# A change to a kernel

A Trainium2 kernel in Tile for eight cores. Each change is traced through the code before it is run; then its result is given, and at the end why.

## The inputs

From the reference program:

~~~python
D_MODEL = 1024
BATCH = 1
SEQ = 512
DEPTH = 1
CHUNK = 64
N_MIXERS = 2
N_GDN_LAYERS = (DEPTH + N_MIXERS - 1) // N_MIXERS
N_SB_LAYERS = DEPTH // N_MIXERS
GDN_HEAD_DIM = 128
GDN_QK_HEADS = D_MODEL // GDN_HEAD_DIM
GDN_V_HEADS = 2 * GDN_QK_HEADS
GDN_KEY_DIM = GDN_QK_HEADS * GDN_HEAD_DIM
GDN_VAL_DIM = GDN_V_HEADS * GDN_HEAD_DIM
GDN_CONV_DIM = 2 * GDN_KEY_DIM + GDN_VAL_DIM
GDN_IN_DIM = GDN_CONV_DIM + GDN_VAL_DIM + 2 * GDN_V_HEADS
CONV_WIDTH = 4
SB_HEAD_DIM = 64
SB_HEADS = D_MODEL // SB_HEAD_DIM
Q_BLOCK = 128
FFN_HIDDEN = -(-(8 * D_MODEL) // (3 * 256)) * 256
EPS = 1e-6
kernel_name = "hybrid_gdn_stickbreaking_trunk"
_drawn_inputs = setup_float32
def setup_float32(seed: int = 0) -> dict:
    key = jax.random.key(0)
    ks = jax.random.split(key, 20)
    nrm = jax.random.normal
    f32 = jnp.float32
    x = nrm(ks[0], (BATCH, SEQ, D_MODEL), f32)
    gdn_w_in = nrm(ks[1], (N_GDN_LAYERS, D_MODEL, GDN_IN_DIM), f32) * D_MODEL ** -0.5
    gdn_conv_w = nrm(ks[2], (N_GDN_LAYERS, GDN_CONV_DIM, CONV_WIDTH), f32) * CONV_WIDTH ** -0.5
    gdn_a_log = jnp.log(jax.random.uniform(ks[3], (N_GDN_LAYERS, GDN_V_HEADS), f32, 1.0, 16.0))
    dt = jnp.exp(jax.random.uniform(ks[4], (N_GDN_LAYERS, GDN_V_HEADS), f32,
                                    math.log(1e-3), math.log(1e-1)))
    gdn_dt_bias = dt + jnp.log(-jnp.expm1(-dt))
    gdn_norm_w = 1.0 + 0.02 * nrm(ks[5], (N_GDN_LAYERS, GDN_HEAD_DIM), f32)
    gdn_w_out = nrm(ks[6], (N_GDN_LAYERS, GDN_VAL_DIM, D_MODEL), f32) * GDN_VAL_DIM ** -0.5
    sb_w_qkv = nrm(ks[7], (N_SB_LAYERS, D_MODEL, 3 * D_MODEL), f32) * D_MODEL ** -0.5
    sb_w_o = nrm(ks[8], (N_SB_LAYERS, D_MODEL, D_MODEL), f32) * D_MODEL ** -0.5
    mix_norm_w = 1.0 + 0.02 * nrm(ks[9], (DEPTH, D_MODEL), f32)
    ffn_norm_w = 1.0 + 0.02 * nrm(ks[10], (DEPTH, D_MODEL), f32)
    ffn_w_gate = nrm(ks[11], (DEPTH, D_MODEL, FFN_HIDDEN), f32) * D_MODEL ** -0.5
    ffn_w_up = nrm(ks[12], (DEPTH, D_MODEL, FFN_HIDDEN), f32) * D_MODEL ** -0.5
    ffn_w_down = nrm(ks[13], (DEPTH, FFN_HIDDEN, D_MODEL), f32) * FFN_HIDDEN ** -0.5
    final_norm_w = 1.0 + 0.02 * nrm(ks[14], (D_MODEL,), f32)
    return {"x": x, "gdn_w_in": gdn_w_in, "gdn_conv_w": gdn_conv_w, "gdn_a_log": gdn_a_log,
            "gdn_dt_bias": gdn_dt_bias, "gdn_norm_w": gdn_norm_w, "gdn_w_out": gdn_w_out,
            "sb_w_qkv": sb_w_qkv, "sb_w_o": sb_w_o, "mix_norm_w": mix_norm_w,
            "ffn_norm_w": ffn_norm_w, "ffn_w_gate": ffn_w_gate, "ffn_w_up": ffn_w_up,
            "ffn_w_down": ffn_w_down, "final_norm_w": final_norm_w}
def setup_float32(seed=0):
    import zlib
    import numpy as np
    out = dict(_drawn_inputs(seed))
    spreads = {}
    factors = {'gdn_norm_w': 4.45, 'mix_norm_w': 2.993, 'ffn_norm_w': 4.415, 'final_norm_w': 2.871}
    for name, (base, spread) in spreads.items():
        noise = np.random.default_rng([zlib.crc32(name.encode()), seed]).standard_normal(out[name].shape)
        drawn = base * np.exp(spread * noise) if base else spread * noise
        out[name] = __import__('jax').numpy.asarray(drawn.astype(out[name].dtype))
    for name, factor in factors.items():
        out[name] = (out[name] * factor).astype(out[name].dtype)
    return out
def setup_inputs():
    return {k: jnp.asarray(v).astype(jnp.bfloat16) for k, v in setup_float32(0).items()}
~~~

## The kernel

This version passes the check below. Parts that the changes do not touch are left out, as marked.

~~~python
from concourse import mybir, masks
import concourse.bass as bass
from concourse.kernels.custom_comms import mesh
AF = mybir.ActivationFunctionType
ALU = mybir.AluOpType
BF = mybir.dt.bfloat16
F32 = mybir.dt.float32
G8 = [list(range(8))]
EPS = 1e-6
ALL = ("core_a", "core_b", "hbm")
def input_shard_spec():
    return {
        "ffn_w_gate": (None, None, ALL),
        "ffn_w_up": (None, None, ALL),
        "ffn_w_down": (None, ALL, None),
    }
def bc(ap, axis, n):
    a = ap.unsqueeze(axis)
    shp = list(a.shape)
    shp[axis] = n
    return a.broadcast_to(shp)
def kernel(tc, ins, outs):
    nc = tc.nc
    V, S, P, T = nc.vector, nc.scalar, nc.gpsimd, nc.tensor
    x = ins["x"][0]
    w_in = ins["gdn_w_in"][0].rearrange("(k p) n -> p k n", p=128)
    with tc.sbuf_pool(name="sb", bufs=1) as sb, tc.psum_pool(name="ps", bufs=8) as pp:
        def tl(shape, dt, name, tag=None):
            if tag:
                return sb.tile(shape, dt, name=name, tag=tag)
            return sb.tile(shape, dt, name=name)
        def bank(name, dt=F32, shape=None, tag="t"):
            return pp.tile(shape or [128, 512], dt, name=name, tag=tag, bufs={"t": 4, "f": 3, "s": 1}[tag])
# ... lines 34 to 36 left out
        for n in range(4):
            nc.sync.dma_start(xt[n][:], x[n * 128 : (n + 1) * 128, :])
        nc.scalar.dma_start(mxn[:], ins["mix_norm_w"][0].rearrange("(k p) -> k p", p=128))
        pid = nc.sync.partition_id()
        wk = tl([128, 8, 128], BF, "wk", "wk")
        wq = tl([128, 8, 128], BF, "wq", "wq")
        wv = tl([128, 8, 256], BF, "wv", "wv")
        wz = tl([128, 8, 256], BF, "wz", "wz")
        wba = tl([128, 8, 4], BF, "wba")
        cw = tl([128, 4, 4], BF, "cw")
        dt_b = tl([128, 2], BF, "dt_b")
        al_b = tl([128, 2], BF, "al_b")
        cv = ins["gdn_conv_w"][0]
        nc.sync.dma_start(wk[:], w_in[:, :, bass.ds(pid * 128 + 1024, 128)])
        nc.sync.dma_start(cw[:, 1, :], cv[bass.ds(pid * 128 + 1024, 128), :])
        nc.sync.dma_start(wba[:, :, 0:2], w_in[:, :, bass.ds(pid * 2 + 6144, 2)])
        nc.sync.dma_start(wba[:, :, 2:4], w_in[:, :, bass.ds(pid * 2 + 6160, 2)])
        nc.sync.dma_start(dt_b[:], ins["gdn_dt_bias"][0:1, bass.ds(pid * 2, 2)].partition_broadcast(128))
        nc.sync.dma_start(al_b[:], ins["gdn_a_log"][0:1, bass.ds(pid * 2, 2)].partition_broadcast(128))
        nc.sync.dma_start(wv[:], w_in[:, :, bass.ds(pid * 256 + 2048, 256)])
        nc.sync.dma_start(cw[:, 2:4, :], cv[bass.ds(pid * 256 + 2048, 256), :].rearrange("(v p) j -> p v j", p=128))
        nc.sync.dma_start(wq[:], w_in[:, :, bass.ds(pid * 128, 128)])
        nc.sync.dma_start(cw[:, 0, :], cv[bass.ds(pid * 128, 128), :])
        nc.sync.dma_start(wz[:], w_in[:, :, bass.ds(pid * 256 + 4096, 256)])
        nc.sync.dma_start(nrm[0:8, :], ins["ffn_norm_w"][0].rearrange("(k p) -> k p", p=128))
        nc.sync.dma_start(nrm[8:16, :], ins["final_norm_w"].rearrange("(k p) -> k p", p=128))
        nc.sync.dma_start(nrm[16:17, :], ins["gdn_norm_w"][0:1, :])
        xo = tl([64, 1024], BF, "xo")
        nc.sync.dma_start(xo[:], x[bass.ds(pid * 64, 64), :])
        wo = tl([128, 16, 1024], BF, "wo")
        for i in range(4):
            nc.sync.dma_start(wo[:, 4 * i : 4 * i + 4, :], ins["gdn_w_out"][0, 512 * i : 512 * i + 512, :].rearrange("(k p) n -> p k n", p=128))
        wg = tl([128, 8, 352], BF, "wg")
        wu = tl([128, 8, 352], BF, "wu")
        wd = tl([128, 3, 1024], BF, "wd")
        nc.sync.dma_start(wg[:], ins["ffn_w_gate"][0].rearrange("(k p) n -> p k n", p=128))
        nc.sync.dma_start(wu[:], ins["ffn_w_up"][0].rearrange("(k p) n -> p k n", p=128))
        nc.sync.dma_start(wd[:, 0:2, :], ins["ffn_w_down"][0, 0:256, :].rearrange("(k p) n -> p k n", p=128))
        nc.sync.dma_start(wd[0:96, 2, :], ins["ffn_w_down"][0, 256:352, :])
        HS = [slice(0, 64), slice(64, 128)]
        E = mybir.EngineType
        v42 = lambda t: t.rearrange("p (n h) -> p n h", h=2)
        idb = tl([128, 128], BF, "idb")
# ... lines 80 to 88 left out
        ones = tl([128, 128], BF, "ones")
# ... lines 90 to 95 left out
        pj = tl([128, 4, 515], BF, "pj")
        rb = tl([128, 512], F32, "rb")
        psm = bank("psm", tag="s")
        pba = psm[:, 0:16].rearrange("p (n c) -> p n c", c=4)
        pst = psm[:, 32:64]
        def mkdg(eng, g):
            eng.tensor_tensor(dg[:, g], bc(idb[:], 1, 4), bc(cw[:, g, :], 2, 128), ALU.mult)
        def proj(gi, w, tag="f"):
            p = bank("pproj", tag=tag)
            for k in range(8):
                T.matmul(p[:], w[:, k, :], hT[:, k, :], start=(k == 0), stop=(k == 7))
            V.tensor_tensor(pj[:, gi, 3:515], p[:], rb[:], ALU.mult)
        def dummy(n):
            for _ in range(n):
                T.matmul(pwarm[:], warm[:, 0:128], warm[:], start=True, stop=True)
        b16 = tl([128, 128], BF, "b16")
        b32 = tl([128, 128], BF, "b32")
        def blockdiag(b, n):
            nb_ = 128 // n
            P.memset(b[:], 1.0)
            v = b[:].rearrange("p (a f) -> p a f", f=n)
            P.affine_select(out=v, in_=v, compare_op=ALU.is_ge, fill=0.0, base=0, pattern=[[-n, nb_], [0, n]], channel_multiplier=1)
            P.affine_select(out=v, in_=v, compare_op=ALU.is_ge, fill=0.0, base=n - 1, pattern=[[n, nb_], [0, n]], channel_multiplier=-1)
        with tc.manual_schedule(engines={E.PE, E.Activation, E.DVE, E.Pool}):
# ... lines 120 to 140 left out
            def xtr(n):
                for k in range(8):
                    T.transpose(pt[n // 2, k // 4][:, k % 4, (n % 2) * 128 : (n % 2) * 128 + 128], xt[n][:, k * 128 : (k + 1) * 128], idb[:])
            def xsq(n):
                junk = sb.tile([128, 1024], BF, name="junk", bufs=1)
                S.activation(junk[:], xt[n][:], AF.Square, scale=1.0 / 32, accum_out=ssx[:, n : n + 1])
            def xr(a, b):
                P.tensor_scalar(ssx[:, a:b], ssx[:, a:b], EPS, None, ALU.add)
                P.tensor_tensor(rx[:, a:b], ssx[:, a:b], mhalf[:, a:b], ALU.pow)
            def xev(eng, hf, k):
                cs = slice(hf * 256, hf * 256 + 256)
                src = pt[hf, k // 4][:, k % 4, :]
                if eng is S:
                    S.activation(hT[:, k, cs], src, AF.Copy, scale=nw[:, 20 + k : 21 + k])
                else:
                    V.tensor_scalar(hT[:, k, cs], src, nw[:, 20 + k : 21 + k], None, ALU.mult)
            xtr(0)
            T.transpose(pnw[:, 20:28], mxn[:], idb[0:8, 0:8])
            junk0 = tl([128, 1024], BF, "junk0")
            V.scalar_tensor_tensor(junk0[:], xt[0][:], 1.0 / 1024, xt[0][:], ALU.mult, ALU.mult, accum_out=ssx[:, 0:1])
            V.tensor_copy(nw[:, 20:28], pnw[:, 20:28])
            xtr(1)
            P.tensor_tensor(Lb[:], BDb[:], Ub[:], ALU.subtract)
            P.memset(mi[:], 0.0)
            P.memset(ms[:], 0.0)
            for hs in HS:
                P.affine_select(out=ms[hs], in_=ms[hs], compare_op=ALU.is_gt, fill=-30000.0, base=0, pattern=[[-1, 64]], channel_multiplier=1)
            for k in range(8):
                xev(V, 0, k)
            xsq(1)
            xtr(2)
            xtr(3)
            xsq(2)
            for hs in HS:
                P.affine_select(out=mi[hs], in_=mi[hs], compare_op=ALU.is_ge, fill=-30000.0, base=0, pattern=[[1, 64]], channel_multiplier=-1)
            xr(0, 3)
            for k in range(4):
                xev(V, 1, k)
            xsq(3)
            xr(3, 4)
            for hs in HS:
                P.tensor_copy(L64[hs], Lb[hs, hs])
            for k in range(4, 8):
                xev(S, 1, k)
            V.tensor_copy(rxh[:], rx[:])
            V.tensor_tensor(rxl[:], rx[:], rxh[:], ALU.subtract)
            mkdg(V, 1)
            for hs in HS:
                P.tensor_copy(U64[hs], Ub[hs, hs])
            P.memset(halfb[:], 0.0)
            P.memset(halfb[0:64, 0, :], 1.0)
# ... lines 192 to 195 left out
            def kproj(hf, ks):
                cs = slice(hf * 256, hf * 256 + 256)
                for k in ks:
                    T.matmul(pk_[:, cs], wk[:, k, :], hT[:, k, cs], start=(k == 0), stop=(k == 7))
            def baproj(hf):
                for n in (2 * hf, 2 * hf + 1):
                    for k in range(8):
                        T.matmul(pba[:, n, :], hT[:, k, n * 128 : (n + 1) * 128], wba[:, k, :], start=(k == 0), stop=(k == 7))
            def rbmm(ns):
                for n in ns:
                    T.matmul(prb[:, n * 128 : (n + 1) * 128], rxh[:, n : n + 1].broadcast_to([128, 128]), idb[:], start=True, stop=False)
                    T.matmul(prb[:, n * 128 : (n + 1) * 128], rxl[:, n : n + 1].broadcast_to([128, 128]), idb[:], start=False, stop=True)
# ... lines 208 to 238 left out
            lb = tl([128, 2, 8], BF, "lb")
            V.scalar_tensor_tensor(v42(gb[:]), v42(sp[:, 0:8]), -1.0, bc(eA[:], 1, 4), ALU.mult, ALU.mult)
            gL = tl([128, 8, 64], BF, "gL")
            gU = tl([128, 8, 64], BF, "gU")
            st = tl([128, 7, 8], F32, "st")
            V.tensor_scalar(st[:, 5], sp[:, 8:16], -1.0, None, ALU.mult)
            V.tensor_scalar(lb[:, 0], sp[:, 8:16], -1.0, None, ALU.mult)
            V.tensor_tensor(lb[:, 1], st[:, 5], lb[:, 0], ALU.subtract)
            V.tensor_tensor(gL[:], bc(L64[:], 1, 8), bc(gb[:], 2, 64), ALU.mult)
            P.tensor_tensor(gU[:], bc(U64[:], 1, 8), bc(gb[:], 2, 64), ALU.mult)
            V.scalar_tensor_tensor(v42(g[:]), v42(sp[:, 0:8]), -1.0, bc(eA[:], 1, 4), ALU.mult, ALU.mult)
            V.tensor_tensor(gl[:], g[:], gb[:], ALU.subtract)
            blockdiag(b16, 16)
            blockdiag(b32, 32)
            pck = bank("pck")
            kth = tl([128, 512], F32, "kth")
            kT = tl([128, 512], BF, "kT")
            sqk = tl([128, 512], BF, "sqk")
            c0, c1 = slice(0, 256), slice(256, 512)
            bv = [bank("pv0"), None]
            def vproj(h, ks):
                for k in ks:
                    T.matmul(bv[h][:], wv[:, k, 128 * h : 128 * h + 128], hT[:, k, :], start=(k == 0), stop=(k == 7))
            for hf in range(2):
                cs = slice(hf * 256, hf * 256 + 256)
                for j in range(4):
                    T.matmul(pck[:, cs], dg[:, 1, j, :], pj[:, 1, hf * 256 + j : hf * 256 + j + 256], start=(j == 0), stop=(j == 3))
            for i in range(2):
                T.matmul(pEs[:], idb[:], bc(lb[:, i], 2, 64), start=False, stop=False)
            vproj(0, range(0, 2))
            T.matmul(pEs[:], Ub[:], gL[:], start=False, stop=True)
# ... lines 270 to 292 left out
            for n in range(4):
                for c in range(2):
                    ks = kT[:, n * 128 + c * 64 : n * 128 + c * 64 + 64]
                    T.matmul(pKK[HS[c], n, :], ks, ks, start=True, stop=True)
            for n in range(4):
                T.matmul(psk[:, n : n + 1], sqk[:, n * 128 : (n + 1) * 128], ones[:, 0:1], start=True, stop=True)
            pkr = bank("pkr", BF, [128, 4, 128])
            for n in range(4):
                T.transpose(pkr[:, n, :], kT[:, n * 128 : (n + 1) * 128], idb[:])
            bv[1] = bank("pv1", tag="f")
            vproj(1, range(0, 5))
            Esv = Es[:].rearrange("p (n h) j -> p n h j", h=2)
            V.tensor_scalar(rk2[:], psk[:], -1.0, -4 * EPS, ALU.mult, ALU.add)
            V.reciprocal(rk2[:], rk2[:])
            def mkN(i):
                for n in (2 * i, 2 * i + 1):
                    V.scalar_tensor_tensor(Ns[i][:, 2 * (n % 2) : 2 * (n % 2) + 2, :], bc(pKK[:, n, :], 1, 2), rk2[:, n : n + 1], Esv[:, n], ALU.mult, ALU.mult)
            mkN(0)
            mkN(1)
            Ei = tl([128, 4, 2, 64], BF, "Ei")
            kr = tl([128, 4, 128], BF, "kr")
            id64 = tl([128, 64], BF, "id64")
            m16 = tl([128, 64], BF, "m16")
            m32 = tl([128, 64], BF, "m32")
            m64 = tl([128, 64], BF, "m64")
            exb = tl([128, 7, 8], BF, "exb")
            nbg = tl([128, 8], BF, "nbg")
            qraw = tl([128, 512], F32, "qraw")
            vraw = [tl([128, 512], F32, f"vraw{h}") for h in range(2)]
            S.activation(vraw[0][:], bv[0][:], AF.Copy)
            S.activation(kr[:], pkr[:], AF.Copy)
            S.activation(Ei[:].rearrange("p n h j -> p (n h) j"), pEi[:], AF.Exp)
            S.activation(ex[:].rearrange("p a b -> p (a b)"), st[:].rearrange("p a b -> p (a b)"), AF.Exp)
            S.preload_act_table_set("silu_and_others")
            V.tensor_copy(exb[:].rearrange("p a b -> p (a b)"), ex[:].rearrange("p a b -> p (a b)"))
            V.tensor_tensor(v42(nbg[:]), v42(ex[:, 6]), bc(rk2[:], 2, 2), ALU.mult)
            mplus = tl([128, 4], F32, "mplus")
            P.memset(mplus[:], 0.5)
            for hs in HS:
                P.tensor_copy(m16[hs], b16[hs, hs])
                P.tensor_copy(id64[hs], idb[hs, hs])
                P.tensor_tensor(m32[hs], b32[hs, hs], b16[hs, hs], ALU.subtract)
                P.tensor_tensor(m64[hs], ones[hs, hs], b32[hs, hs], ALU.subtract)
            mkdg(P, 2)
            mkdg(P, 3)
            def mm(out, lhsT, rhs, start=True, stop=True):
                for m in range(4):
                    for c in range(2):
                        T.matmul(out[HS[c], m, :], lhsT[HS[c], m, :], rhs[HS[c], m, :], start=start, stop=(start or m == 3))
            def pb(name, dt=F32):
                return bank(name, dt, [128, 4, 64])
            D = [dict(N=Ns[i]) for i in range(2)]
            kd = tl([128, 8, 128], BF, "kd")
            kbn = tl([128, 8, 128], BF, "kbn")
            def tstep(name, f, eng, add=None):
                def run():
                    ps_ = []
                    for i in range(2):
                        p = pb("p" + name)
                        f(p, D[i])
                        ps_.append(p)
                    for i in range(2):
                        t = tl([128, 4, 64], BF, f"{name}_{i}")
                        if add == "I":
                            V.tensor_tensor(t[:], ps_[i][:], bc(id64[:], 1, 4), ALU.add)
                        elif add:
                            V.tensor_tensor(t[:], ps_[i][:], D[i][add][:], ALU.add)
                        elif eng[i] == "S":
                            S.activation(t[:], ps_[i][:], AF.Copy)
                        else:
                            V.tensor_copy(t[:], ps_[i][:])
                        D[i][name] = t
                return run
            def first():
                ps_ = []
                for i in range(2):
# ... lines 369 to 371 left out
                    for m in range(4):
                        for c in range(2):
                            T.transpose(pNT[HS[c], m, :], Ns[i][HS[c], m, :], idb[HS[c], HS[c]])
                    for nm in ("N16", "T1", "N16T", "NT", "B32T", "B64T"):
                        d[nm] = tl([128, 4, 64], BF, f"{nm}_{i}")
                    V.tensor_tensor(d["N16"][:], Ns[i][:], bc(m16[:], 1, 4), ALU.mult)
                    V.tensor_tensor(d["N16T"][:], pNT[:], bc(m16[:], 1, 4), ALU.mult)
                for i in range(2):
                    S.activation(D[i]["NT"][:], ps_[i][:], AF.Copy)
                for i in range(2):
                    d = D[i]
                    V.tensor_tensor(d["T1"][:], d["N16"][:], bc(id64[:], 1, 4), ALU.add)
                for i in range(2):
                    P.tensor_tensor(D[i]["B32T"][:], D[i]["NT"][:], bc(m32[:], 1, 4), ALU.mult)
            def pool2(h):
                P.tensor_tensor(pj[:, 2 + h, 3:515], vraw[h][:], rb[:], ALU.mult)
            def pool3():
                for i in range(2):
                    P.tensor_tensor(D[i]["B64T"][:], D[i]["NT"][:], bc(m64[:], 1, 4), ALU.mult)
                P.tensor_scalar(rk[:], rk2[:], -1.0, None, ALU.mult)
                P.tensor_tensor(rk[:], rk[:], mplus[:], ALU.pow)
            def e_q():
                S.activation(qraw[:], bq[0][:], AF.Copy)
                mkdg(P, 0)
                P.tensor_tensor(pj[:, 0, 3:515], qraw[:], rb[:], ALU.mult)
            bq = []
            def u_q(ks):
                def f():
                    if not bq:
                        bq.append(bank("pq", tag="f"))
                    for k in ks:
                        T.matmul(bq[0][:], wq[:, k, :], hT[:, k, :], start=(k == 0), stop=(k == 7))
                return f
            def e_kd(m):
                S.activation(kd[:, m, :], kr[:, m // 2, :], AF.Copy, scale=ex[:, 4, m : m + 1])
            W1 = tl([128, 8, 128], BF, "W1")
            W2 = tl([128, 8, 64], BF, "W2")
            GT = tl([128, 8, 128], BF, "GT")
            BT = tl([128, 8, 64], BF, "BT")
            def mmw(p, lhsT, rhs, i, start=True):
                for m in range(4):
                    for c in range(2):
                        T.matmul(p[HS[c], m, :], lhsT[HS[c], m, :], rhs[HS[c], 4 * i + m, :], start=start, stop=(start or m == 3))
            def w1(i):
                p = bank("pW1", F32, [128, 4, 128])
                mmw(p, D[i]["T5"], kd, i)
                S.activation(W1[:, 4 * i : 4 * i + 2, :], p[:, 0:2], AF.Copy)
                V.tensor_copy(W1[:, 4 * i + 2 : 4 * i + 4, :], p[:, 2:4])
            def w2(i):
                p = pb("pW2")
                mmw(p, D[i]["T5"], ATf, i)
                S.activation(W2[:, 4 * i : 4 * i + 4, :], p[:], AF.Copy)
            def gt(i):
                p = bank("pGT", F32, [128, 4, 128])
                T.matmul(p[:], idb[:], W1[:, 4 * i : 4 * i + 4, :], start=True, stop=False)
                mmw(p, D[i]["X2"], W1, i, start=False)
                S.activation(GT[:, 4 * i : 4 * i + 2, :], p[:, 0:2], AF.Copy)
                V.tensor_copy(GT[:, 4 * i + 2 : 4 * i + 4, :], p[:, 2:4])
            def bt(i):
                p = pb("pBT")
                mmw(p, D[i]["X2"], W2, i)
                V.tensor_tensor(BT[:, 4 * i : 4 * i + 4, :], p[:], W2[:, 4 * i : 4 * i + 4, :], ALU.add)
            crit = [
                first,
                tstep("P2", lambda p, d: mm(p, d["N16T"], d["N16"]), "VS"),
                tstep("P2T", lambda p, d: mm(p, d["N16"], d["N16T"]), "SV"),
                tstep("P4", lambda p, d: mm(p, d["P2T"], d["P2"]), "VS"),
                tstep("P4T", lambda p, d: mm(p, d["P2"], d["P2T"]), "SV"),
                tstep("T2", lambda p, d: mm(p, d["P2T"], d["T1"]), "V", "T1"),
                tstep("P8T", lambda p, d: mm(p, d["P4"], d["P4T"]), "V", "I"),
                tstep("T3", lambda p, d: mm(p, d["P4T"], d["T2"]), "V", "T2"),
                tstep("T4", lambda p, d: mm(p, d["P8T"], d["T3"]), "VS"),
                tstep("T4T", lambda p, d: mm(p, d["T3"], d["P8T"]), "SV"),
                tstep("X", lambda p, d: mm(p, d["B32T"], d["T4"]), "VS"),
                tstep("T5", lambda p, d: mm(p, d["T4T"], d["X"]), "V", "T4"),
                tstep("X2", lambda p, d: mm(p, d["B64T"], d["T5"]), "VS"),
            ]
            dE = tl([128, 8, 64], BF, "dE")
            qT = tl([128, 512], BF, "qT")
            qr = tl([128, 4, 128], BF, "qr")
            AT = tl([128, 4, 2, 64], BF, "AT")
            ATf = AT[:].rearrange("p n h j -> p (n h) j")
            sqq = tl([128, 512], BF, "sqq")
            s2 = tl([128, 4], F32, "s2")
            sq = tl([128, 4], F32, "sq")
# ... lines 457 to 460 left out
            B = {}
            def u_qconv():
                B["pcq"] = p = bank("pcq", tag="f")
                for j in range(4):
                    T.matmul(p[:], dg[:, 0, j, :], pj[:, 0, j : j + 512], start=(j == 0), stop=(j == 3))
            def e_qconv():
                S.activation(qT[:], B["pcq"][:], AF.Silu)
            def u_qk():
                B["pQK"] = p = bank("pQK", F32, [128, 4, 64], "f")
                for n in range(4):
                    for c in range(2):
                        cs = slice(n * 128 + c * 64, n * 128 + c * 64 + 64)
                        T.matmul(p[HS[c], n, :], kT[:, cs], qT[:, cs], start=True, stop=True)
                B["pqr"] = p = bank("pqr", BF, [128, 4, 128], "f")
                for n in range(4):
                    T.transpose(p[:, n, :], qT[:, n * 128 : (n + 1) * 128], idb[:])
            qk_s = tl([128, 4, 64], BF, "qk_s")
            def e_qk():
                S.activation(qk_s[:], B["pQK"][:], AF.Copy)
                S.activation(qr[:], B["pqr"][:], AF.Copy)
                P.tensor_tensor(sqq[:], qT[:], qT[:], ALU.mult)
                P.tensor_tensor(AT[:], bc(qk_s[:], 2, 2), Ei[:], ALU.mult)
            def u_psq():
                for n in range(4):
                    T.matmul(psm[:, 128 + n : 129 + n], sqq[:, n * 128 : (n + 1) * 128], ones[:, 0:1], start=True, stop=True)
            def e_psq():
                V.tensor_scalar(s2[:], psm[:, 128:132], EPS, 16384.0, ALU.add, ALU.mult)
                V.reciprocal(s2[:], s2[:])
                V.tensor_scalar(sq[:], s2[:], 128.0, None, ALU.mult)
                P.tensor_tensor(sq[:], sq[:], mplus[:], ALU.pow)
            def e_v(h):
                S.activation(vraw[h][:], bv[h][:], AF.Copy)
            def u_v1(ks):
                def f():
                    if bv[1] is None:
                        bv[1] = bank("pv1", tag="f")
                    vproj(1, ks)
                return f
            def u_vconv(half):
                def f():
                    B["pvc", half] = p = bank("pvc", F32, [128, 2, 2, 128], "f")
                    for h in range(2):
                        for n2 in range(2):
                            n = half * 2 + n2
                            for j in range(4):
                                T.matmul(p[:, n2, h, :], pj[:, 2 + h, n * 128 + j : n * 128 + j + 128], dg[:, 2 + h, j, :], start=(j == 0), stop=(j == 3))
                return f
            def e_vconv(half):
                if half == 0:
                    V.tensor_tensor(v42(vsc[:]), v42(ex[:, 5]), bc(rk[:], 2, 2), ALU.mult)
                S.activation(vh[:, half * 2 : half * 2 + 2], B["pvc", half][:], AF.Silu)
                ms_ = slice(4 * half, 4 * half + 4)
                P.tensor_tensor(vb[:, ms_], vh[:, half * 2 : half * 2 + 2].rearrange("p n h d -> p (n h) d"), bc(vsc[:, ms_], 2, 128), ALU.mult)
            def u_z(n, part):
                def f():
                    if part == 0:
                        B["pz", n] = bank("pz", F32, [128, 256], "f")
                    for k in range(4 * part, 4 * part + 4):
                        T.matmul(B["pz", n][:], hT[:, k, n * 128 : (n + 1) * 128], wz[:, k, :], start=(k == 0), stop=(k == 7))
                return f
            def e_z(n):
                S.activation(sz[:, n, :], B["pz", n][:], AF.Silu, scale=rx[:, n : n + 1])
                P.tensor_tensor(sz[:, n, :], sz[:, n, :], sq[:, n : n + 1].broadcast_to([128, 256]), ALU.mult)
            nop = lambda: None
            def u_nw():
                pnw = B["pnw"] = bank("pnw2", BF, [128, 28], "f")
                T.transpose(pnw[:, 0:17], nrm[:], idb[0:17, 0:17])
            def seq(*fs):
                def f():
                    for g_ in fs:
                        g_()
                return f
            kds = lambda *ms_: (lambda: [e_kd(m) for m in ms_])
            fill = [
                (nop, lambda: pool2(0)),
                (u_v1(range(5, 8)), lambda: e_v(1)),
                (u_q(range(0, 3)), seq(lambda: pool2(1), pool3)),
                (nop, nop),
                (u_q(range(3, 6)), kds(0, 1)),
                (u_vconv(0), lambda: e_vconv(0)),
                (u_q(range(6, 8)), seq(e_q, kds(2, 3))),
                (nop, kds(4, 5)),
                (u_vconv(1), seq(lambda: e_vconv(1), kds(6, 7))),
                (nop, nop),
                (u_qconv, e_qconv),
                (nop, nop),
                (u_qk, e_qk),
            ]
            pend = nop
            for c_, (uu, ee) in zip(crit, fill):
                c_()
                pend()
                uu()
                pend = ee
            pend()
            QT = tl([128, 2, 8, 64], BF, "QT")
            MT = tl([128, 2, 8, 128], BF, "MT")
            def op_M(i, c, eng):
                p = bank("pMT", F32, [128, 4, 128])
                for m in range(4):
                    T.matmul(p[:, m, :], kbn[HS[c], 4 * i + m, :], GT[HS[c], 4 * i + m, :], start=True, stop=True)
                o_ = MT[:, c, 4 * i : 4 * i + 4, :]
                if eng is V:
                    V.tensor_copy(o_, p[:])
                else:
                    S.activation(o_, p[:], AF.Copy)
            def op_Q(i, c):
                p = bank("pQT", F32, [128, 4, 64], "f")
                for m in range(4):
                    mm_ = 4 * i + m
                    T.matmul(p[:, m, :], qr[HS[c], mm_ // 2, :], dE[HS[c], mm_, :], start=True, stop=False)
                    T.matmul(p[:, m, :], kbn[HS[c], mm_, :], BT[HS[c], mm_, :], start=False, stop=True)
                S.activation(QT[:, c, 4 * i : 4 * i + 4, :], p[:], AF.Copy)
# ... lines 574 to 579 left out
            GV = {}
            def op_GV(ch):
                if ch > 6:
                    return
                n, c = ch // 2, ch % 2
                GV[ch] = p = bank("pGV", F32, [128, 2, 128])
                for h in range(2):
                    T.matmul(p[:, h, :], GT[HS[c], 2 * n + h, :], vb[HS[c], 2 * n + h, :], start=(h == 0), stop=(ch == 0 and h == 1))
            def chain(ch):
                n, c = ch // 2, ch % 2
                hist.append(list(Ss))
                if ch == 7:
                    return
                p = GV[ch]
                if ch > 0:
                    for h in range(2):
                        T.matmul(p[:, h, :], MT[:, c, 2 * n + h, :], Ss[h][:], start=False, stop=(h == 1))
                for h in range(2):
                    m = 2 * n + h
                    Sn = sb.tile([128, 128], BF, name=f"S{h}_{ch}")
                    if ch > 0:
                        V.scalar_tensor_tensor(Sn[:], Ss[h][:], ex[:, 2 + c, m : m + 1], p[:, h, :], ALU.mult, ALU.add)
                    else:
                        V.tensor_copy(Sn[:], p[:, h, :])
                    Ss[h] = Sn
                if ch >= 1:
                    op_GV(ch + 2)
            def outmm(n):
                B["po", n] = po = bank("po", F32, [128, 2, 128], "f" if n < 2 else "t")
                for h in range(2):
                    for c in range(2):
                        T.matmul(po[HS[c], h, :], BT[HS[c], 2 * n + h, :], vb[HS[c], 2 * n + h, :], start=(h == 0), stop=(n == 0 and c == 0 and h == 1))
                for c in range(2):
                    if n == 0 and c == 0:
                        continue
                    for h in range(2):
                        T.matmul(po[HS[c], h, :], QT[:, c, 2 * n + h, :], hist[2 * n + c][h][:], start=False, stop=(h == 1))
            def outa(n):
                po = B["po", n]
                for h in range(2):
                    m = 2 * n + h
                    jk = sb.tile([128, 128], BF, name="jk", bufs=2)
                    S.activation(jk[:], po[:, h, :], AF.Square, accum_out=oss[:, m : m + 1])
                ms2 = slice(2 * n, 2 * n + 2)
                V.tensor_scalar(orr[:, ms2], oss[:, ms2], s2[:, n : n + 1], EPS, ALU.mult, ALU.add)
                P.tensor_tensor(orr[:, ms2], orr[:, ms2], mhalf[:, 0:2], ALU.pow)
            def outb(n):
                po = B["po", n]
                for h in range(2):
                    m = 2 * n + h
                    V.scalar_tensor_tensor(og[:, m, :], po[:, h, :], orr[:, m : m + 1], sz[:, n, h * 128 : h * 128 + 128], ALU.mult, ALU.mult)
            def outc(n):
                p = bank("poT", BF, [128, 2, 128])
                for h in range(2):
                    T.transpose(p[:, h, :], og[:, 2 * n + h, :], idb[:])
                S.activation(oT[:, :, n * 128 : (n + 1) * 128], p[:], AF.Copy, scale=nw[:, 16:17])
            z = lambda n, part: u_z(n, part)()
            def dummy2(n):
                p = bank("pwarm2", tag="f")
                for _ in range(n):
                    T.matmul(p[:], warm[:, 0:128], warm[:], start=True, stop=True)
            P.tensor_tensor(kbn[:].rearrange("p (n h) d -> p n h d", h=2), bc(kr[:], 2, 2), bc(v42(nbg[:]), 3, 128), ALU.mult)
            P.tensor_tensor(dE[:], bc(id64[:], 1, 8), bc(exb[:, 0], 2, 64), ALU.mult)
            w1(0)
            w1(1)
            u_psq()
            gt(0)
            w2(0)
            z(0, 0)
            op_GV(0)
            op_GV(1)
            op_M(0, 1, V)
            op_M(0, 0, S)
            e_psq()
            z(0, 1)
            gt(1)
            u_nw()
            V.tensor_copy(nw[:, 0:17], B["pnw"][:, 0:17])
            chain(0)
            op_GV(2)
            bt(0)
            w2(1)
            e_z(0)
            chain(1)
            op_Q(0, 1)
            z(1, 0)
            chain(2)
            op_M(1, 0, S)
            z(1, 1)
            chain(3)
            op_M(1, 1, S)
            op_Q(0, 0)
            e_z(1)
            chain(4)
            bt(1)
            outmm(0)
            z(2, 0)
            outa(0)
            chain(5)
            op_Q(1, 0)
            z(2, 1)
            outmm(1)
            chain(6)
            e_z(2)
            op_Q(1, 1)
            outa(1)
            outb(0)
            chain(7)
            z(3, 0)
            outmm(2)
            outb(1)
            outmm(3)
            outa(2)
            outa(3)
            z(3, 1)
            outc(0)
            e_z(3)
            outc(1)
            outb(2)
            outb(3)
            outc(2)
            outc(3)
            dummy2(4)
            S.preload_act_table_set("sqrt_and_others")
        oA = tl([128, 8, 2, 64], BF, "oA")
        mesh.tile_mesh_alltoall_device(tc, oA[:], oT[:], "R p h (S t) -> S p R h t", replica_groups=G8)
        epsb = tl([128, 1], F32, "epsb")
        P.memset(epsb[:], EPS)
        with tc.manual_schedule(engines={E.PE, E.Activation, E.DVE}):
            pxo = bank("pxo", BF, [128, 8, 64], "f")
            for k in range(8):
                T.transpose(pxo[:, k, :], xo[:, k * 128 : (k + 1) * 128], idb[0:64, 0:64])
            xoT = tl([128, 8, 64], BF, "xoT")
            S.activation(xoT[:], pxo[:], AF.Copy)
            x1 = tl([128, 8, 64], F32, "x1")
            x2 = tl([128, 8, 64], F32, "x2")
# ... lines 716 to 722 left out
            def normmm(j):
                for c in (2 * j, 2 * j + 1):
                    T.matmul(pn[:], ones[:], sqx[:, c, :], start=(c == 0), stop=(c == 7))
# ... lines 726 to 755 left out
        with tc.manual_schedule(engines={E.PE, E.Activation, E.DVE}):
# ... lines 757 to 760 left out
            def gmm(i, w, p, ks):
                n = 128 if i < 2 else 96
                for k in ks:
                    T.matmul(p[0:n, :].rearrange("p (r t) -> p r t", t=64), w[:, k, i * 128 : i * 128 + n], h2A[k // 2][:, :, k % 2, :], start=(k == 0), stop=(k == 7))
# ... lines 765 to 768 left out
            def gate(i):
                n = 128 if i < 2 else 96
                gmm(*grp[2 * i], range(2, 8))
                tg = sb.tile([128, 512], F32, name="tg", bufs=1)
                sg_[i] = sb.tile([128, 512], BF, name="sg", bufs=1)
                sr_[i] = sb.tile([128, 512], BF, name="sr", bufs=2)
                V.tensor_tensor(tg[0:n, :], grp[2 * i][2][0:n, :], rAf[0:n, :], ALU.mult)
                S.activation(sg_[i][0:n, :], tg[0:n, :], AF.Silu)
                V.tensor_tensor(sr_[i][0:n, :], sg_[i][0:n, :], rbf[0:n, :], ALU.mult)
            def up(i):
                n = 128 if i < 2 else 96
                gmm(*grp[2 * i + 1], range(2, 8))
                V.tensor_tensor(act[0:n, i, :], grp[2 * i + 1][2][0:n, :], sr_[i][0:n, :], ALU.mult)
# ... lines 782 to 788 left out
            def down(c, is_):
                if c not in py:
                    py[c] = bank("py")
                for i in is_:
                    n = 128 if i < 2 else 96
                    T.matmul(py[c][:], wd[0:n, i, c * 128 : (c + 1) * 128], act[0:n, i, :], start=(i == 0), stop=(i == 2))
            def dev(c):
                if c % 2 == 0:
                    V.tensor_copy(yb[c // 2][:, c % 2, :], py[c][:])
                else:
                    S.activation(yb[c // 2][:, c % 2, :], py[c][:], AF.Copy)
# ... lines 800 to 818 left out
            def ysum(j):
                js = slice(2 * j, 2 * j + 2)
                p2 = bank("p2", F32, [128, 2, 64], "f")
                for r in range(8):
                    T.matmul(p2[:], idb[:], yA[j][:, r], start=(r == 0), stop=(r == 7))
                V.tensor_tensor(x2[:, js], p2[:], x1[:, js], ALU.add)
                S.activation(sqy[:, js], x2[:, js], AF.Square)
                V.tensor_tensor(y2[:, js], x2[:, js], bc(nw[:, 8 + 2 * j : 10 + 2 * j], 2, 64), ALU.mult)
            def yfin(j):
                for c in (2 * j, 2 * j + 1):
                    for a in range(2):
                        T.matmul(pnc[HS[a], :], sqy[:, c, :], ones[:, 0:1], start=(c == 0), stop=(c == 7))
                for c in (2 * j, 2 * j + 1):
                    T.transpose(pf_[(c % 4) // 2][HS[c // 4], c % 2, :], y2[:, c, :], idb[:])
# ... lines 833 to 856 left out
~~~

## The check

Each version is built for the chip and then run in the instruction-level simulator with its race detector on. The run must end, and the outputs must be finite and agree with the reference within bounds. A version can fail by a data race, a semaphore race, a deadlock, NaN or inf, wrong values, a read of memory that it has not written, or a refusal by the build. The simulator fills memory that was never written with NaN and refuses most reads of bytes that still belong to an earlier tile. Tile gives a tile its slot at its first write; tiles of one tag take their slots in the order in which the code first writes them, while other ready work may be reordered; a deadlock over slots is found when the kernel is built.

## Change 1, to the kernel above

~~~diff
--- before.py
+++ after.py
@@ -53,10 +53,10 @@
         nc.sync.dma_start(wba[:, :, 2:4], w_in[:, :, bass.ds(pid * 2 + 6160, 2)])
         nc.sync.dma_start(dt_b[:], ins["gdn_dt_bias"][0:1, bass.ds(pid * 2, 2)].partition_broadcast(128))
         nc.sync.dma_start(al_b[:], ins["gdn_a_log"][0:1, bass.ds(pid * 2, 2)].partition_broadcast(128))
+        nc.sync.dma_start(cw[:, 2:4, :], cv[bass.ds(pid * 256 + 2048, 256), :].rearrange("(v p) j -> p v j", p=128))
+        nc.sync.dma_start(cw[:, 0, :], cv[bass.ds(pid * 128, 128), :])
         nc.sync.dma_start(wv[:], w_in[:, :, bass.ds(pid * 256 + 2048, 256)])
-        nc.sync.dma_start(cw[:, 2:4, :], cv[bass.ds(pid * 256 + 2048, 256), :].rearrange("(v p) j -> p v j", p=128))
         nc.sync.dma_start(wq[:], w_in[:, :, bass.ds(pid * 128, 128)])
-        nc.sync.dma_start(cw[:, 0, :], cv[bass.ds(pid * 128, 128), :])
         nc.sync.dma_start(wz[:], w_in[:, :, bass.ds(pid * 256 + 4096, 256)])
         nc.sync.dma_start(nrm[0:8, :], ins["ffn_norm_w"][0].rearrange("(k p) -> k p", p=128))
         nc.sync.dma_start(nrm[8:16, :], ins["final_norm_w"].rearrange("(k p) -> k p", p=128))
@@ -173,6 +173,8 @@
             xsq(2)
             for hs in HS:
                 P.affine_select(out=mi[hs], in_=mi[hs], compare_op=ALU.is_ge, fill=-30000.0, base=0, pattern=[[1, 64]], channel_multiplier=-1)
+            blockdiag(b16, 16)
+            blockdiag(b32, 32)
             xr(0, 3)
             for k in range(4):
                 xev(V, 1, k)
@@ -248,8 +250,20 @@
             P.tensor_tensor(gU[:], bc(U64[:], 1, 8), bc(gb[:], 2, 64), ALU.mult)
             V.scalar_tensor_tensor(v42(g[:]), v42(sp[:, 0:8]), -1.0, bc(eA[:], 1, 4), ALU.mult, ALU.mult)
             V.tensor_tensor(gl[:], g[:], gb[:], ALU.subtract)
-            blockdiag(b16, 16)
-            blockdiag(b32, 32)
+            mkdg(P, 2)
+            mkdg(P, 3)
+            id64 = tl([128, 64], BF, "id64")
+            m16 = tl([128, 64], BF, "m16")
+            m32 = tl([128, 64], BF, "m32")
+            m64 = tl([128, 64], BF, "m64")
+            mplus = tl([128, 4], F32, "mplus")
+            P.memset(mplus[:], 0.5)
+            for hs in HS:
+                P.tensor_copy(m16[hs], b16[hs, hs])
+                P.tensor_copy(id64[hs], idb[hs, hs])
+                P.tensor_tensor(m32[hs], b32[hs, hs], b16[hs, hs], ALU.subtract)
+                P.tensor_tensor(m64[hs], ones[hs, hs], b32[hs, hs], ALU.subtract)
+            mkdg(P, 0)
             pck = bank("pck")
             kth = tl([128, 512], F32, "kth")
             kT = tl([128, 512], BF, "kT")
@@ -309,32 +323,23 @@
                     V.scalar_tensor_tensor(Ns[i][:, 2 * (n % 2) : 2 * (n % 2) + 2, :], bc(pKK[:, n, :], 1, 2), rk2[:, n : n + 1], Esv[:, n], ALU.mult, ALU.mult)
             mkN(0)
             mkN(1)
+            V.tensor_tensor(pj[:, 2, 3:515], bv[0][:], rb[:], ALU.mult)
             Ei = tl([128, 4, 2, 64], BF, "Ei")
             kr = tl([128, 4, 128], BF, "kr")
-            id64 = tl([128, 64], BF, "id64")
-            m16 = tl([128, 64], BF, "m16")
-            m32 = tl([128, 64], BF, "m32")
-            m64 = tl([128, 64], BF, "m64")
             exb = tl([128, 7, 8], BF, "exb")
             nbg = tl([128, 8], BF, "nbg")
-            qraw = tl([128, 512], F32, "qraw")
-            vraw = [tl([128, 512], F32, f"vraw{h}") for h in range(2)]
-            S.activation(vraw[0][:], bv[0][:], AF.Copy)
             S.activation(kr[:], pkr[:], AF.Copy)
             S.activation(Ei[:].rearrange("p n h j -> p (n h) j"), pEi[:], AF.Exp)
             S.activation(ex[:].rearrange("p a b -> p (a b)"), st[:].rearrange("p a b -> p (a b)"), AF.Exp)
             S.preload_act_table_set("silu_and_others")
             V.tensor_copy(exb[:].rearrange("p a b -> p (a b)"), ex[:].rearrange("p a b -> p (a b)"))
             V.tensor_tensor(v42(nbg[:]), v42(ex[:, 6]), bc(rk2[:], 2, 2), ALU.mult)
-            mplus = tl([128, 4], F32, "mplus")
-            P.memset(mplus[:], 0.5)
-            for hs in HS:
-                P.tensor_copy(m16[hs], b16[hs, hs])
-                P.tensor_copy(id64[hs], idb[hs, hs])
-                P.tensor_tensor(m32[hs], b32[hs, hs], b16[hs, hs], ALU.subtract)
-                P.tensor_tensor(m64[hs], ones[hs, hs], b32[hs, hs], ALU.subtract)
-            mkdg(P, 2)
-            mkdg(P, 3)
+            P.tensor_scalar(rk[:], rk2[:], -1.0, None, ALU.mult)
+            P.tensor_tensor(rk[:], rk[:], mplus[:], ALU.pow)
+            kbn = tl([128, 8, 128], BF, "kbn")
+            P.tensor_tensor(kbn[:].rearrange("p (n h) d -> p n h d", h=2), bc(kr[:], 2, 2), bc(v42(nbg[:]), 3, 128), ALU.mult)
+            dE = tl([128, 8, 64], BF, "dE")
+            P.tensor_tensor(dE[:], bc(id64[:], 1, 8), bc(exb[:, 0], 2, 64), ALU.mult)
             def mm(out, lhsT, rhs, start=True, stop=True):
                 for m in range(4):
                     for c in range(2):
@@ -343,7 +348,6 @@
                 return bank(name, dt, [128, 4, 64])
             D = [dict(N=Ns[i]) for i in range(2)]
             kd = tl([128, 8, 128], BF, "kd")
-            kbn = tl([128, 8, 128], BF, "kbn")
             def tstep(name, f, eng, add=None):
                 def run():
                     ps_ = []
@@ -383,17 +387,11 @@
                     V.tensor_tensor(d["T1"][:], d["N16"][:], bc(id64[:], 1, 4), ALU.add)
                 for i in range(2):
                     P.tensor_tensor(D[i]["B32T"][:], D[i]["NT"][:], bc(m32[:], 1, 4), ALU.mult)
-            def pool2(h):
-                P.tensor_tensor(pj[:, 2 + h, 3:515], vraw[h][:], rb[:], ALU.mult)
             def pool3():
                 for i in range(2):
                     P.tensor_tensor(D[i]["B64T"][:], D[i]["NT"][:], bc(m64[:], 1, 4), ALU.mult)
-                P.tensor_scalar(rk[:], rk2[:], -1.0, None, ALU.mult)
-                P.tensor_tensor(rk[:], rk[:], mplus[:], ALU.pow)
             def e_q():
-                S.activation(qraw[:], bq[0][:], AF.Copy)
-                mkdg(P, 0)
-                P.tensor_tensor(pj[:, 0, 3:515], qraw[:], rb[:], ALU.mult)
+                V.tensor_tensor(pj[:, 0, 3:515], bq[0][:], rb[:], ALU.mult)
             bq = []
             def u_q(ks):
                 def f():
@@ -446,7 +444,6 @@
                 tstep("T5", lambda p, d: mm(p, d["T4T"], d["X"]), "V", "T4"),
                 tstep("X2", lambda p, d: mm(p, d["B64T"], d["T5"]), "VS"),
             ]
-            dE = tl([128, 8, 64], BF, "dE")
             qT = tl([128, 512], BF, "qT")
             qr = tl([128, 4, 128], BF, "qr")
             AT = tl([128, 4, 2, 64], BF, "AT")
@@ -465,6 +462,7 @@
                     T.matmul(p[:], dg[:, 0, j, :], pj[:, 0, j : j + 512], start=(j == 0), stop=(j == 3))
             def e_qconv():
                 S.activation(qT[:], B["pcq"][:], AF.Silu)
+                P.tensor_tensor(sqq[:], qT[:], qT[:], ALU.mult)
             def u_qk():
                 B["pQK"] = p = bank("pQK", F32, [128, 4, 64], "f")
                 for n in range(4):
@@ -478,8 +476,7 @@
             def e_qk():
                 S.activation(qk_s[:], B["pQK"][:], AF.Copy)
                 S.activation(qr[:], B["pqr"][:], AF.Copy)
-                P.tensor_tensor(sqq[:], qT[:], qT[:], ALU.mult)
-                P.tensor_tensor(AT[:], bc(qk_s[:], 2, 2), Ei[:], ALU.mult)
+                V.tensor_tensor(AT[:], bc(qk_s[:], 2, 2), Ei[:], ALU.mult)
             def u_psq():
                 for n in range(4):
                     T.matmul(psm[:, 128 + n : 129 + n], sqq[:, n * 128 : (n + 1) * 128], ones[:, 0:1], start=True, stop=True)
@@ -488,8 +485,8 @@
                 V.reciprocal(s2[:], s2[:])
                 V.tensor_scalar(sq[:], s2[:], 128.0, None, ALU.mult)
                 P.tensor_tensor(sq[:], sq[:], mplus[:], ALU.pow)
-            def e_v(h):
-                S.activation(vraw[h][:], bv[h][:], AF.Copy)
+            def e_v1():
+                V.tensor_tensor(pj[:, 3, 3:515], bv[1][:], rb[:], ALU.mult)
             def u_v1(ks):
                 def f():
                     if bv[1] is None:
@@ -532,19 +529,19 @@
                 return f
             kds = lambda *ms_: (lambda: [e_kd(m) for m in ms_])
             fill = [
-                (nop, lambda: pool2(0)),
-                (u_v1(range(5, 8)), lambda: e_v(1)),
-                (u_q(range(0, 3)), seq(lambda: pool2(1), pool3)),
+                (u_v1(range(5, 8)), nop),
+                (u_q(range(0, 3)), e_v1),
+                (u_q(range(3, 6)), pool3),
+                (u_q(range(6, 8)), nop),
+                (u_vconv(0), seq(e_q, kds(0, 1))),
+                (nop, lambda: e_vconv(0)),
+                (u_vconv(1), kds(2, 3)),
+                (nop, lambda: e_vconv(1)),
+                (u_qconv, seq(e_qconv, kds(4, 5))),
                 (nop, nop),
-                (u_q(range(3, 6)), kds(0, 1)),
-                (u_vconv(0), lambda: e_vconv(0)),
-                (u_q(range(6, 8)), seq(e_q, kds(2, 3))),
-                (nop, kds(4, 5)),
-                (u_vconv(1), seq(lambda: e_vconv(1), kds(6, 7))),
-                (nop, nop),
-                (u_qconv, e_qconv),
-                (nop, nop),
-                (u_qk, e_qk),
+                (u_qk, seq(e_qk, kds(6, 7))),
+                (u_z(0, 0), nop),
+                (u_z(0, 1), nop),
             ]
             pend = nop
             for c_, (uu, ee) in zip(crit, fill):
@@ -605,7 +602,7 @@
                 if ch >= 1:
                     op_GV(ch + 2)
             def outmm(n):
-                B["po", n] = po = bank("po", F32, [128, 2, 128], "f" if n < 2 else "t")
+                B["po", n] = po = bank("po", F32, [128, 2, 128], "f" if n < 1 else "t")
                 for h in range(2):
                     for c in range(2):
                         T.matmul(po[HS[c], h, :], BT[HS[c], 2 * n + h, :], vb[HS[c], 2 * n + h, :], start=(h == 0), stop=(n == 0 and c == 0 and h == 1))
@@ -638,66 +635,62 @@
                 p = bank("pwarm2", tag="f")
                 for _ in range(n):
                     T.matmul(p[:], warm[:, 0:128], warm[:], start=True, stop=True)
-            P.tensor_tensor(kbn[:].rearrange("p (n h) d -> p n h d", h=2), bc(kr[:], 2, 2), bc(v42(nbg[:]), 3, 128), ALU.mult)
-            P.tensor_tensor(dE[:], bc(id64[:], 1, 8), bc(exb[:, 0], 2, 64), ALU.mult)
             w1(0)
             w1(1)
+            w2(0)
+            w2(1)
+            z(1, 0)
+            gt(0)
             u_psq()
-            gt(0)
-            w2(0)
-            z(0, 0)
+            z(1, 1)
+            bt(0)
             op_GV(0)
             op_GV(1)
             op_M(0, 1, V)
+            chain(0)
             op_M(0, 0, S)
+            gt(1)
             e_psq()
-            z(0, 1)
-            gt(1)
+            z(2, 0)
+            op_GV(2)
+            chain(1)
             u_nw()
             V.tensor_copy(nw[:, 0:17], B["pnw"][:, 0:17])
-            chain(0)
-            op_GV(2)
-            bt(0)
-            w2(1)
+            op_M(1, 0, S)
             e_z(0)
-            chain(1)
+            bt(1)
+            chain(2)
             op_Q(0, 1)
-            z(1, 0)
-            chain(2)
-            op_M(1, 0, S)
-            z(1, 1)
+            e_z(1)
+            op_M(1, 1, S)
             chain(3)
-            op_M(1, 1, S)
             op_Q(0, 0)
-            e_z(1)
             chain(4)
-            bt(1)
             outmm(0)
-            z(2, 0)
+            z(2, 1)
             outa(0)
+            op_Q(1, 0)
             chain(5)
-            op_Q(1, 0)
-            z(2, 1)
+            e_z(2)
             outmm(1)
+            z(3, 0)
+            op_Q(1, 1)
             chain(6)
-            e_z(2)
-            op_Q(1, 1)
             outa(1)
+            z(3, 1)
+            outmm(2)
             outb(0)
+            e_z(3)
             chain(7)
-            z(3, 0)
-            outmm(2)
-            outb(1)
             outmm(3)
             outa(2)
+            outb(1)
             outa(3)
-            z(3, 1)
             outc(0)
-            e_z(3)
             outc(1)
             outb(2)
+            outc(2)
             outb(3)
-            outc(2)
             outc(3)
             dummy2(4)
             S.preload_act_table_set("sqrt_and_others")
~~~

### Trace

1. Hunks in order.
- DMA block: the `cw[:, 2:4, :]` and `cw[:, 0, :]` loads move ahead of `wv` and `wq` on the sync queue. Same tiles, same slices.
- `blockdiag(b16, 16)` and `blockdiag(b32, 32)` move earlier on Pool, before `xr(0, 3)`.
- After `gl`: `mkdg(P, 2)`, `mkdg(P, 3)`, `id64`/`m16`/`m32`/`m64`/`mplus`, and `mkdg(P, 0)` are now here.
- After `mkN(1)`: `pj[:, 2]` is written by DVE straight from `bv[0]`; `vraw` and `qraw` go; `rk`, `kbn` and `dE` are computed on Pool here.
- `pool2` removed; `pool3` and `e_q` shortened; `e_q` and `e_v1` read PSUM on DVE.
- `sqq` moves to `e_qconv`; `AT` moves to DVE.
- `fill` reordered; it now issues `u_z(0, 0)` and `u_z(0, 1)`.
- `outmm`: only n = 0 uses tag "f" (3 banks); the rest use "t" (4 banks).
- The tail is reordered.

2. DMA moves. Could `mkdg(P, 0)` read `cw[:, 0, :]` before it lands? Tile tracks the read against the DMA write and puts a semaphore between them; the load is traced far earlier. Closed.

3. Pool moves. `blockdiag` needs only `b16` and `b32`, allocated above it. `m16[hs]` reads `b16[hs, hs]`, now written earlier in Pool order; `id64` reads `idb`, and `m64` reads `ones`. The Trainium skill warns that Pool instructions do not synchronise the Q7 cores, but these copies stay on their own partitions, and Tile emits the semaphores in any case. Closed by the `for hs in HS` slices, which use the same partitions on both sides.

4. Pool block after `mkN(1)`. `rk` reads `rk2`, finished by `V.reciprocal`, and `mplus`, set earlier. `kbn` reads `kr` (ScalarE, just above) and `nbg` (DVE, just above). `dE` reads `id64` and `exb`, both written above. The allocation of `rk` is in a part left out, so its place is not judged. No operand here is PSUM, and the same instructions stood on Pool before the change, so Pool is legal.

5. DVE reads of PSUM. `V.tensor_tensor(pj[:, 2, 3:515], bv[0][:], rb[:], ALU.mult)` has one PSUM input provided `rb` is SBUF, and `rb = tl([128, 512], F32, "rb")` says so. `e_v1` and `e_q` have the same form. `AT` reads `qk_s` and `Ei`, both SBUF. Legal.

6. The `fill` loop issues c_, then the previous `ee`, then `uu`. The order is: first; u_v1(5..7); P2; u_q(0..2); P2T, e_v1, u_q(3..5); P4, pool3, u_q(6..7); P4T, u_vconv(0); T2, e_q, kd0-1; P8T, e_vconv(0), u_vconv(1); T3, kd2-3; T4, e_vconv(1), u_qconv; T4T, e_qconv, kd4-5; X, u_qk; T5, e_qk, kd6-7, u_z(0,0); X2, u_z(0,1).
Is every producer ahead of its consumer? u_vconv(0) needs `pj[:, 2]` (after mkN), `pj[:, 3]` (e_v1, two steps earlier) and `dg[:, 2:4]` (step 3). u_qconv needs e_q, issued after T2. All eight `kd` blocks precede `w1`. The k ranges 0-2, 3-5, 6-7 complete `pq` before e_q. Closed.

7. Tag "f" inside the loop. pv1 is live from before; pq makes two; e_v1 frees pv1; pvc0 makes two again; e_q frees pq; e_vconv(0) runs before pvc1; pvc1 is freed before pcq; pcq is freed before pQK and pqr; e_qk frees both before pz0. The count never exceeds 3. On leaving the loop one "f" bank is held by pz0, whose only reader is `e_z(0)`.

8. Tag "f" in the tail, run by hand. Each `z(n, 0)` takes a bank with `bank("pz", F32, [128, 256], "f")`, freed only after `e_z(n)`.
- start: pz0. One held.
- `z(1, 0)`: pz1. Two.
- `z(1, 1)`: same tile.
- `z(2, 0)`: pz2. Three held, the whole of `"f": 3`.
- `op_GV(2)`, `chain(1)`: tag "t" only, no release of "f".
- `u_nw()`: `bank("pnw2", BF, [128, 28], "f")`, a fourth tile.
Which release can supply its bank? pz0 by `e_z(0)`, pz1 by `e_z(1)`, pz2 by `e_z(2)`. All three calls stand after `u_nw()`.

9. Is that only a delay? The data of pz0 is complete and ScalarE is a different engine, so `e_z(0)` could in principle run while PE waits. But the block is `tc.manual_schedule(engines={E.PE, E.Activation, E.DVE, E.Pool})`, taken as keeping the written order on those engines. The lines are:
`u_nw()` / `V.tensor_copy(nw[:, 0:17], B["pnw"][:, 0:17])` / `op_M(1, 0, S)` / `e_z(0)`.
PE: the transpose into pnw2 comes before the four matmuls of `op_M(1, 0)`.
ScalarE: `S.activation(o_, p[:], AF.Copy)` of `op_M(1, 0)` comes before the Silu of `e_z(0)`.
So pnw2's transpose needs the release of pz0; that needs `e_z(0)`; in ScalarE order that follows the MT copy; the copy needs `op_M(1, 0)`'s matmuls; in PE order those follow the transpose. The cycle is closed. pz1 and pz2 are no help: `e_z(1)` is later on ScalarE, and `z(2, 1)`, which finishes pz2, is later on PE.

10. Check against the old order, to see that the count is sound. There, at `u_nw()` only pz0 was held, so pnw2 was second. Later po0, pz2 and one pQT made three; then po0, po1 and pQT made three after `e_z(2)`. The old order stayed at 3. The new `"f" if n < 1 else "t"` relieves "f" only from `outmm(1)` on, long after `u_nw()`.

11. Tag "t" in the tail, briefly. w1, w2, gt, bt and op_M tiles are emptied by their own copies. GV0 is freed in `chain(0)`, GV1 in `chain(1)` before GV3 is taken; two GV tiles plus transient ones fit in four. po1, po2 and po3 plus one poT make four, and `outb(1)` stands before `outc(0)`. No cycle here.

12. Dataflow in the tail. `outmm(0)` uses hist[1] and `op_Q(0, 1)`; `outmm(2)` uses hist[4], hist[5] and both `op_Q(1, c)`; `outmm(3)` follows `chain(7)`. `op_M(1, 0)` and `op_GV(4)` follow `gt(1)`. `e_z(0)` follows `e_psq()`, which gives `sq`. `w2` follows `AT`. All producers come first, so values would be right if the order could run.

13. Weighing. Everything except step 9 closes, with the allocation place of `rk` not visible. Step 9 is a fourth live tile in a three-bank tag whose only usable release stands behind a ScalarE copy that waits on PE work behind the blocked write. It does not depend on timing. The doubt left is whether the in-order block might still let `e_z(0)` pass the MT copy on ScalarE. The forecast is a slot deadlock, found when the kernel is built.

Verdict before the run: it deadlocks (chance of passing: 8 in 100).

### Result

The version deadlocked.

~~~text
concourse.bass_interp.DeadlockException: Deadlock detected!
Tile pnw2_1058 (needed by I-1059, InstMatmult from kernel.py::524) is waiting for a slot of tag 'f' of pool 'ps' (bufs=3); all of that tag's slots are held by pz_1041, pz_889, pz_968.
If the tiles on a line above must be live at the same time, raise bufs= for their tag or give some of them another tag.
Core 0, ins I-1060, InstTensorCopy from kernel.py::658 deadlocked waiting for instruction I-1059, InstMatmult from kernel.py::524 to complete in instruction I-1060
Core 0, ins I-1062, InstMatmult from kernel.py::558 deadlocked waiting for instruction I-1059, InstMatmult from kernel.py::524 to start in instruction I-1062
Core 0, ins I-1063, InstMatmult from kernel.py::558 deadlocked waiting for instruction I-1062, InstMatmult from kernel.py::558 to start in instruction I-1063
Core 0, ins I-1064, InstMatmult from kernel.py::558 deadlocked waiting for instruction I-1063, InstMatmult from kernel.py::558 to start in instruction I-1064
Core 0, ins I-1066, InstActivation from kernel.py::563 deadlocked waiting for instruction I-1063, InstMatmult from kernel.py::558 to complete in instruction I-1066
Core 0, ins I-1066, InstActivation from kernel.py::563 deadlocked waiting for instruction I-1065, InstMatmult from /
~~~

## Trying a fix

Steps 8 and 9 found it: I-1059 needs `pnw2_1058`, while `pz_889`, `pz_968` and `pz_1041` hold all three "f" slots, and I-1066 is the `MT` copy ahead of `e_z(0)`. Taking and emptying `pnw2` before `z(2, 0)` keeps the count at three.

~~~diff
--- before.py
+++ after.py
@@ -652,9 +652,9 @@
             gt(1)
             e_psq()
+            u_nw()
+            V.tensor_copy(nw[:, 0:17], B["pnw"][:, 0:17])
             z(2, 0)
             op_GV(2)
             chain(1)
-            u_nw()
-            V.tensor_copy(nw[:, 0:17], B["pnw"][:, 0:17])
             op_M(1, 0, S)
             e_z(0)
~~~

At `u_nw()` only pz0 and pz1 are held. The DVE copy that frees pnw2 waits only for work written before `z(2, 0)`. Then `e_z(0)` frees a bank before `op_Q(0, 1)`, and pz2, po0 and a pQT make three later, then po0, pz3 and a pQT. Tag "t" stays within four. The remaining risk is a race or a value error that the deadlock hid; the printed producers all precede their readers. Chance of passing: 90 in 100.

The patched version passed the check.

The run confirms that one bank fewer at `u_nw()` ends the deadlock and that nothing behind it fails the check; the patched version was not run on a chip. It cures the fault. With pz0 and pz1 still held, `z(2, 0)` takes the slot that pnw2 frees, so it waits for the DVE copy into `nw`. Moving `z(2, 0)` below `e_z(0)` would be another place to mend, which no run tested.

## Why change 1 failed

A tag's slot is freed only after its tile's last use, here a read, and in `tc.manual_schedule` that read keeps its written place on its engine. The rule comes from how Tile gives out slots, and the passing run, which changes nothing but the place of `u_nw()` and its copy, bears it out. Before the change `z(1, 0)` and `z(2, 0)` stood after `u_nw()`, so pnw2 was the second tile.

On a chip. The build stops while the instructions are being ordered, so no program exists and nothing reaches a chip.

The trace in hindsight. Steps 8 and 9 decided it, and they hold. Step 3 closes falsely: "Closed by the `for hs in HS` slices, which use the same partitions on both sides". Pool counts its cores from the operand's start partition. `b16[:]` starts at 0, so partitions 64 to 127 are written by cores 4 to 7, while the copies starting at 64 use cores 0 to 3. Different cores meet there, and only the semaphore Tile places orders them, so the step's conclusion stands on its words about Tile's semaphores and not on the slices.

Step 9 took it that `manual_schedule` keeps the written order. The message shows it on PE, and the deadlock itself shows that `e_z(0)` did not pass the copy on ScalarE, which answers step 13's doubt. Step 4 left the place of `rk` open; the patched version passes with those lines kept. Step 7's opening count rests partly on left-out lines. No second fault showed.

To carry over. When reordering moves a PSUM tile's first write earlier or its last reader later, recount the live tiles of that tag at every new tile. Where the count exceeds the tag's banks, check whether the releasing read stands, in written order on its engine, behind work that waits for the new tile, directly or through another engine's order.
